# A change to a kernel

A Trainium2 kernel in Tile. Each change is traced through the code before it is run; then its result is given, and at the end why.

## The inputs

From the reference program:

~~~python
D_MODEL = 1024
BATCH = 1
SEQ = 256
DEPTH = 2
CHUNK = 64
Q_BLOCK = 128
N_MIXERS = 4
D_MIX = D_MODEL
GROUP_WIDTH = D_MIX // N_MIXERS
N_HEADS = 4
HEAD_DIM = GROUP_WIDTH // N_HEADS
D_FF = 11 * D_MODEL // 4
CONV_K = 4
SSD_GROUPS = 2
SSD_STATE = 64
ROPE_BASE = 10000.0
RET_DECAY_OFFSET = 5.0
RMS_EPS = 1e-6
N_MOD = 9
FOX_COLS = 3 * GROUP_WIDTH + N_HEADS
MLSTM_COLS = 4 * GROUP_WIDTH + 2 * N_HEADS
RET_COLS = 4 * GROUP_WIDTH
SSD_COLS = 2 * GROUP_WIDTH + 2 * SSD_GROUPS * SSD_STATE + N_HEADS
D_IN_PROJ = FOX_COLS + MLSTM_COLS + RET_COLS + SSD_COLS
kernel_name = 'hybrid_chunk_causal_encoder'
_drawn_inputs = setup_inputs
def setup_inputs(seed: int = 0) -> dict:
    key = jax.random.key(seed)
    ks = jax.random.split(key, 25)
    f32 = jnp.float32
    L, D, W, H = DEPTH, D_MODEL, GROUP_WIDTH, N_HEADS
    def nrm(k, shape, s):
        return s * jax.random.normal(k, shape, f32)
    dt0 = jnp.exp(jax.random.uniform(ks[20], (L, H), f32, math.log(1e-3), math.log(1e-1)))
    return {
        'x': nrm(ks[0], (BATCH, SEQ, D), 1.0),
        'c': nrm(ks[1], (BATCH, D), 1.0),
        'ada_w': nrm(ks[2], (L, D, N_MOD * D), 0.5 * D ** -0.5),
        'ada_b': nrm(ks[3], (L, N_MOD * D), 0.02),
        'norm_g': 1.0 + nrm(ks[4], (L, 3, D), 0.02),
        'ffn1_w13': nrm(ks[5], (L, D, 2 * D_FF), D ** -0.5),
        'ffn1_w2': nrm(ks[6], (L, D_FF, D), D_FF ** -0.5),
        'ffn2_w13': nrm(ks[7], (L, D, 2 * D_FF), D ** -0.5),
        'ffn2_w2': nrm(ks[8], (L, D_FF, D), D_FF ** -0.5),
        'w_in': nrm(ks[9], (L, D, D_IN_PROJ), D ** -0.5),
        'w_out': nrm(ks[10], (L, D_MIX, D), D_MIX ** -0.5),
        'fox_fb': 3.0 + nrm(ks[11], (L, H), 0.5),
        'mlstm_conv_w': nrm(ks[12], (L, CONV_K, 2 * W), CONV_K ** -0.5),
        'mlstm_conv_b': nrm(ks[13], (L, 2 * W), 0.02),
        'mlstm_ib': nrm(ks[14], (L, H), 0.1),
        'mlstm_fb': jnp.linspace(3.0, 6.0, H, dtype=f32)[None, :] + nrm(ks[15], (L, H), 0.1),
        'mlstm_norm_g': 1.0 + nrm(ks[16], (L, W), 0.02),
        'ret_norm_g': 1.0 + nrm(ks[17], (L, W), 0.02),
        'ssd_conv_w': nrm(ks[18], (L, CONV_K, W + 2 * SSD_GROUPS * SSD_STATE), CONV_K ** -0.5),
        'ssd_conv_b': nrm(ks[19], (L, W + 2 * SSD_GROUPS * SSD_STATE), 0.02),
        'ssd_dt_bias': dt0 + jnp.log(-jnp.expm1(-dt0)),
        'ssd_A_log': jnp.log(jax.random.uniform(ks[21], (L, H), f32, 1.0, 16.0)),
        'ssd_D': 1.0 + nrm(ks[22], (L, H), 0.1),
        'ssd_norm_g': 1.0 + nrm(ks[23], (L, W), 0.02),
        'final_g': 1.0 + nrm(ks[24], (D,), 0.02),
    }
def setup_inputs(seed=0):
    import zlib
    import numpy as np
    out = dict(_drawn_inputs(seed))
    spreads = {}
    factors = {'norm_g': 4.983,
     'fox_fb': 3.208,
     'mlstm_conv_b': 64.0,
     'mlstm_ib': 64.0,
     'mlstm_norm_g': 64.0,
     'ret_norm_g': 8.0,
     'ssd_conv_b': 26.286,
     'ssd_A_log': 2.796,
     'ssd_norm_g': 50.181,
     'final_g': 8.172,
     'ssd_D': 8.0}
    for name, (base, spread) in spreads.items():
        noise = np.random.default_rng([zlib.crc32(name.encode()), seed]).standard_normal(out[name].shape)
        drawn = base * np.exp(spread * noise) if base else spread * noise
        out[name] = jnp.asarray(drawn.astype(out[name].dtype))
    for name, factor in factors.items():
        out[name] = (out[name] * factor).astype(out[name].dtype)
    return out
~~~

## The kernel

This version passes the check below. Parts that the changes do not touch are left out, as marked.

~~~python
from contextlib import ExitStack, contextmanager
import numpy as np
import concourse.bass as bass
import concourse.tile as tile
from concourse import mybir
from concourse._compat import with_exitstack
F32 = mybir.dt.float32
F32R = mybir.dt.float32r
AF = mybir.ActivationFunctionType
ALU = mybir.AluOpType
AX = mybir.AxisListType
P = 128
D = 1024
T = 256
L = 2
KT = D // P
NFF = 22
NS = 6
# ... lines 19 to 21 left out
TS = T + 2
# ... lines 23 to 28 left out
C_ADAB, C_NG, C_MW, C_MB, C_SW, C_SB = 0, 72, 96, 112, 116, 132
R_GB, R_AL, R_D, R_MG, R_RG, R_SG = 0, 16, 20, 24, 280, 536
FM = ["sx", "sbc", "mq", "mk", "fq", "fk", "rq", "rk"]
NL, NM = 3, 3
W2_ORDER = ([(k, f) for k in range(NL) for f in range(NFF - NM)]
            + [(k, f) for k in range(NL) for f in range(NFF - NM, NFF)]
# ... lines 35 to 56 stand in the diff
def trunk_kernel(
    ctx: ExitStack,
    tc: tile.TileContext,
    xT_in: bass.AP,
# ... lines 61 to 79 left out
):
# ... lines 81 to 89 left out
    cp = ctx.enter_context(tc.tile_pool(name="cp", bufs=1))
    wp = ctx.enter_context(tc.tile_pool(name="wp", bufs=2))
    hp = ctx.enter_context(tc.tile_pool(name="hp", bufs=1))
    tp = ctx.enter_context(tc.tile_pool(name="tp", bufs=2))
    ps_a = ctx.enter_context(tc.tile_pool(name="ps_a", bufs=4, space=bass.MemoryType.PSUM))
# ... lines 95 to 97 left out
    def in_order():
        traced = nc.cur_bb.bb.instructions
        n = len(traced)
        yield
# ... lines 102 to 108 left out
        return ps_a.tile([P, 512], F32, tag="a", name="pa")
# ... lines 110 to 117 left out
    rot = tab[:, 12, :]
# ... lines 119 to 125 left out
    pool.memset(ap=half, constant=-0.5)
    epsc = cp.tile([P, 1], F32, name="epsc")
    pool.memset(ap=epsc, constant=EPS)
# ... lines 129 to 132 left out
    def silu2_of(v, th):
        act.activation(out=th, in_=v, func=AF.Tanh, scale=0.5)
        dve.scalar_tensor_tensor(out=v, in0=th, scalar=1.0, in1=v, op0=ALU.add, op1=ALU.mult)
    def load_consts(r0):
# ... lines 137 to 141 left out
        pool.memset(ap=crow, constant=0.0)
        sp.dma_start(out=crow[0:1, :], in_=c_in)
        silu2_of(ck, cp.tile([P, KT], F32, name="cth0"))
        return crow
    def spread_c(crow):
        for j in range(2):
# ... lines 148 to 151 left out
            dve.scalar_tensor_tensor(out=cact[:, cs], in0=cact[:, cs], scalar=1.0, in1=o, op0=ALU.add, op1=ALU.mult)
# ... lines 153 to 159 left out
    def load_more():
        sp.dma_start(out=tab[:, 2:], in_=tab_in[:, 2:])
        sp.dma_start(out=fg, in_=fg_in)
        pool.memset(ap=amask1[:, :P], constant=0.0)
        pool.tensor_copy(out=amask1[:, P:], in_=amask)
        for d, v in ((identR, ident), (amaskTR, amaskT), (onesR, ones), (SLR, SL)):
            act.activation(out=d, in_=v, func=AF.Copy)
# ... lines 167 to 170 left out
    def split(raw):
        a, b = raw.shape[1:]
        v = lambda t: t[:, : a * b].rearrange("p (a b) -> p a b", a=a)
        pl, n = wp, NHW
        if spare[0] is not None:
            spare[1] = (spare[1] + 1) % (NHW + NSP)
            if spare[1] >= NHW:
                pl, n = spare[0], NSP
        hi = v(pl.tile([P, HW], F32R, tag="whi", name="whi", bufs=n))
        lo = v(pl.tile([P, HW], F32R, tag="wlo", name="wlo", bufs=n))
        act.activation(out=hi, in_=raw, func=AF.Copy)
        dve.tensor_tensor(out=lo, in0=raw, in1=hi.bitcast(F32), op=ALU.subtract)
        return hi, lo
    def raw_tile():
        return wp.tile([P, HW], F32, tag="raw", name="raw", bufs=NRAW)
    def wload(src, n, a, b):
        out = []
        for i in range(n):
            raw = raw_tile()[:, : a * b]
# ... lines 190 to 257 left out
    bg_pool = [None, 1]
# ... lines 259 to 275 left out
        s.R = s.rows = None
# ... lines 277 to 303 left out
    def stat_end(s):
        stat_sum(s, True)
        v = stat_rs(s.ps)
        def rows():
# ... lines 308 to 310 left out
        v = tp.tile([P, 2], F32, tag="rs", name="rs")
# ... lines 312 to 314 left out
    def stat_R(v, o, pin=False):
# ... lines 316 to 319 left out
        R = tp.tile([P, T], F32, tag="R", name="R", bufs=1)
# ... lines 321 to 338 left out
    def norm_tile(l, i, R, hh, hl, k, split=False):
# ... lines 340 to 343 left out
        def parts():
# ... lines 345 to 350 left out
    def norm_h(s):
        h = norm_alloc()
        for k in range(KT):
            norm_tile(s.l, s.i, s.R, h[0], h[1], k)
        return h
# ... lines 356 to 358 left out
    def first_chunks():
        with tc.tile_pool(name="r0", bufs=R0) as r0, in_order():
            return first_in(r0)
    def first_in(r0):
        def load(src, n):
            raw = r0.tile([P, 2 * D], F32, tag="raw0", name="raw0")[:, :n]
# ... lines 365 to 370 left out
        def row(o):
            rows = r0.tile([P, T], F32, tag="arow", name="arow", bufs=2)
# ... lines 373 to 386 left out
        st = stat_begin()
# ... lines 388 to 395 left out
        rows = row(ao)
        R = stat_R(v, oR)
        c = ada_cols(rows)
        warm_up(*wm, NW[3])
        os = [bank_a() if x < 4 else bank_b() for x in range(NS)]
        for k in range(KT):
            sh, raw = raws[k]
            rv = raw.rearrange("p (n a b) -> p n a b", n=2, b=P)
# ... lines 404 to 425 left out
            if more:
                rows = row(ao)
# ... lines 428 to 438 left out
    def ffn(l, i, w13, w2, st, done=None):
        with tc.tile_pool(name=f"fp{l}{i}", bufs=1) as fp:
# ... lines 441 to 443 left out
    def ffn_in(fp, l, i, w13, w2, st, done):
        sh = fp.tile([P, NFF, T], F32R, tag="sh", name="sh")
        sl = fp.tile([P, NFF, T], F32R, tag="sl", name="sl")
        def gate_out(c, a, g, ba=None, th_bias=None):
            th = tp.tile([P, T], F32, tag="th", name="th")
# ... lines 449 to 462 left out
        if first:
            h, os = st
# ... lines 465 to 469 left out
                v = tp.tile([P, 4], F32, tag="fb", name="fb")
# ... lines 471 to 492 left out
                rows_of[l] = cp.tile([P, NC_ROW], F32, tag="row", name="row", bufs=1)
# ... lines 494 to 502 left out
        st = None
        os = {}
        for n, (k, f) in enumerate(W2_ORDER):
# ... lines 506 to 508 left out
            if f == 0:
                os[k] = bank_a()[:, :T]
            ww = w[n % 16 // 8]
            mm3(os[k], (ww[0][:, n % 8, :], ww[1][:, n % 8, :]), (sh[:, f, :], sl[:, f, :]), f == 0, f == NFF - 1)
# ... lines 513 to 516 left out
            if k == LAG:
                st = done()
            with tc.high_priority(HP):
                resid(l, 3 * i + 2, k, os[k])
                if k >= LAG:
                    for x in range(0 if k == LAG else k, k + 1):
                        pre_tile(st, x)
        return st
    def second_last(l, i, w2, sh, sl):
        sec = 3 * i + 2
        st = stat_begin()
        xg = hp.tile([P, LT, T], F32, tag="u", name="xg", bufs=2)
        y = hp.tile([P, 2, D], F32, tag="u", name="y", bufs=2)
        fr = tp.tile([P, T], F32, tag="fr", name="fr", bufs=1)
        sp.dma_start(out=fr, in_=row_in[l][R_FG:].partition_broadcast(P))
        gr = tp.tile([P, T], F32, tag="gr", name="gr", bufs=1)
        os = {}
        tails = []
        for n, (k, f) in enumerate(W2_LAST):
            if n % 16 == 0:
                w = wload(w2[l, n // 16], 2, 8, P)
                background()
                if n + 16 > LT * NFF:
                    tails.extend(w)
            if k >= LT:
                continue
            if f == 0:
                os[k] = bank_a()[:, :T]
            ww = w[n % 16 // 8]
            mm3(os[k], (ww[0][:, n % 8, :], ww[1][:, n % 8, :]), (sh[:, f, :], sl[:, f, :]), f == 0, f == NFF - 1)
# ... lines 547 to 550 left out
            with tc.high_priority(HP):
                resid(l, sec, k, os[k])
                act.activation(out=xg[:, k, :], in_=xT[:, k, :], func=AF.Copy, scale=fg[:, k:k + 1])
                stat_tile(st, k)
# ... lines 555 to 559 left out
        def turns():
            for k in range(LT, KT):
                c = 8 * sec + k
                pin(pe.matmul(rb[:, (k - LT) * P:(k - LT + 1) * P], lhsT=cond[l][:, c:c + 1].to_broadcast([P, P]), rhs=ident,
                              start=True, stop=True))
            act.activation(out=gr, in_=rb[:, :T], func=AF.Copy)
# ... lines 566 to 571 left out
            stat_sum(st, True)
            pre = tp.tile([P, 2], F32, tag="rs", name="pre")
            act.activation(out=pre, in_=st.ps, func=AF.Identity, scale=1.0 / D, bias=epsc)
            return pre
        off = LT * NFF % 16
        for t in range(2):
            ts = slice(t * P, (t + 1) * P)
            o = bank_a()[:, :T]
            for f in range(NFF):
                if t == 0 and f == LF:
                    pre = turns()
# ... lines 583 to 587 left out
            with tc.high_priority(HP2):
                u = tp.tile([P, T], F32, tag="th", name="lu")
                q = tp.tile([P, T], F32, tag="xr", name="lq")
                v = tp.tile([P, 1], F32, tag="lv", name="lv")
                dve.tensor_tensor(out=u, in0=o, in1=gr, op=ALU.mult)
                dve.tensor_tensor(out=u, in0=u, in1=xt[:, t * T:(t + 1) * T], op=ALU.add)
                dve.tensor_tensor_reduce(out=q, in0=u, in1=u, scale=1.0, scalar=0.0, op0=ALU.mult, op1=ALU.add, accum_out=v)
                dve.scalar_tensor_tensor(out=v, in0=v, scalar=1.0 / D, in1=pre[:, t:t + 1], op0=ALU.mult, op1=ALU.add)
                pool.tensor_tensor(out=v, in0=v, in1=half[:, :1], op=ALU.pow)
                act.activation(out=y[:, t, :512], in_=tok[t], func=AF.Copy, scale=v)
# ... lines 598 to 601 left out
    def conv_silu(mp, o, l, cw, cb, tiles):
        a = mp.tile([P, 2, T], F32, tag="cva", name="cva")
        for j, tl in enumerate(tiles):
            w = lambda q: col[:, l, cw + 4 * tl + q:cw + 4 * tl + q + 1]
            act.activation(out=a[:, j, :], in_=o[:, j, :], func=AF.Identity, scale=w(3),
                           bias=col[:, l, cb + tl:cb + tl + 1])
            for q in range(3):
                d = 3 - q
                dve.scalar_tensor_tensor(out=a[:, j, d:], in0=o[:, j, :T - d], scalar=w(q), in1=a[:, j, d:],
                                         op0=ALU.mult, op1=ALU.add)
        th = mp.tile([P, 2, T], F32, tag="cvt", name="cvt")
        act.activation(out=th, in_=a, func=AF.Tanh, scale=0.5)
        return th, a
    def silu2(o, th, a):
# ... lines 616 to 622 stand in the diff
        h = []
        kz = [mp.tile([P, 4, T], F32, name=f"kz{i}") for i in range(2)]
        bz = mp.tile([P, 2, T], F32, name="bz")
        row = rows_of[l]
# ... lines 627 to 635 left out
            return o
        v = {}
        def proj_first(name):
            w = wload(wfm[l, FM.index(name)], 2, KT, P)
# ... lines 640 to 654 stand in the diff
            src = wtm[l, TM.index(name)].rearrange("p (a b) -> p a b", a=KT)
            os = [bank_a()[:, :n] for t in range(2)]
            for q in range(2):
                raw = raw_tile()[:, : 4 * n].rearrange("p (a b) -> p a b", a=4)
                sp.dma_start(out=raw[:, :, :256], in_=src[:, 4 * q:4 * q + 4])
                if n > 256:
                    sp.dma_start(out=raw[:, :, 256:], in_=wgate[l][:, 4 * q:4 * q + 4])
                wh, wl = split(raw)
                for t in range(2):
                    ts = slice(t * P, (t + 1) * P)
                    for y in range(4):
                        k = 4 * q + y
                        pe.matmul(os[t], lhsT=h[0][:, k, ts], rhs=wh[:, y, :], start=(k == 0), stop=False)
                        pe.matmul(os[t], lhsT=h[0][:, k, ts], rhs=wl[:, y, :], start=False, stop=False)
                        pe.matmul(os[t], lhsT=h[1][:, k, ts], rhs=wh[:, y, :], start=False, stop=(k == KT - 1))
            return os
        def tm_evac(os, tag):
            v = mp.tile([P, 2, 256], F32, tag=tag, name=tag, bufs=2)
            for t in range(2):
                act.activation(out=v[:, t, :], in_=os[t][:, :256], func=AF.Copy)
            return v
        def tm_silu2(os, tag, g=None):
            th = mp.tile([P, 2, 256], F32, tag="cvt", name="tth")
            v = mp.tile([P, 2, 256], F32, tag=tag, name=tag)
            for t in range(2):
                act.activation(out=th[:, t, :], in_=os[t][:, :256], func=AF.Tanh, scale=0.5)
                silu2(v[:, t, :], th[:, t, :], os[t][:, :256])
                if g is not None:
                    pool.tensor_tensor(out=v[:, t, :], in0=v[:, t, :], in1=g, op=ALU.mult)
            return v
        def pad_copy(dst, fn):
            for j in range(2):
                ps = slice(64 * j, 64 * j + 64)
                n = dst.shape[1] // 2
                fn(dst.rearrange("p (n j) t -> p j n t", j=2)[ps, j], ps)
        def to_fm(y):
            o = bank_b()
            for t in range(2):
                for j in range(2):
                    pe.transpose(o[:, j * T + t * P:j * T + (t + 1) * P], y[:, t, j * P:(j + 1) * P], ident)
            return o
        yh = mp.tile([P, 4, 2, T], F32R, tag="yh", name="yh")
        yl = mp.tile([P, 4, 2, T], F32R, tag="yl", name="yl")
        turns = []
        def put_y(m, o):
            h = yh[:, m].rearrange("p a b -> p (a b)")
            act.activation(out=h, in_=o, func=AF.Copy)
            dve.tensor_tensor(out=yl[:, m].rearrange("p a b -> p (a b)"), in0=o, in1=h.bitcast(F32), op=ALU.subtract)
        def pv_tm(pt0, pt1, v):
            o = bank_b()
            for t in range(2):
                for h in range(4):
                    oo = o[:, t * 256 + 64 * h:t * 256 + 64 * h + 64]
                    vs = slice(64 * h, 64 * h + 64)
                    pe.matmul(oo, lhsT=pt0[:, h, t * P:(t + 1) * P], rhs=v[:, 0, vs], start=True, stop=(t == 0))
                    if t == 1:
                        pe.matmul(oo, lhsT=pt1[:, h, :], rhs=v[:, 1, vs], start=False, stop=True)
            return o.rearrange("p (t h d) -> p t h d", t=2, h=4)
        def row_sums(g):
            gpi = mp.tile([P, 4, P], F32, tag="pt1", name="gpi")
            gp, gi = gpi[:, :2], gpi[:, 2:]
            rows = mp.tile([P, 3 * P], F32R, tag="rows", name="rows")
            rt = mp.tile([40, 3 * P], F32R, tag="hsq", name="rt")
            for t in (gpi, rows.bitcast(F32)):
                pool.memset(ap=t, constant=0.0)
# ... lines 720 to 724 left out
            pe.matmul(o[:, :T].rearrange("p (a b) -> p a b", a=2), lhsT=gi[:, 0, :],
                      rhs=ident.unsqueeze(1).to_broadcast([P, 2, P]), start=False, stop=True)
            pe.matmul(o[:, T:T + P], lhsT=gp[:, 1, :], rhs=nU, start=True, stop=False)
            pe.matmul(o[:, T:T + P], lhsT=gi[:, 1, :], rhs=ident, start=False, stop=True)
            act.activation(out=rows[:8], in_=o[:8, :3 * P], func=AF.Copy)
            act.activation(out=rt[32:40], in_=o[32:40, :3 * P], func=AF.Copy)
            dve.tensor_tensor(out=rows[32:40], in0=o[32:40, :3 * P], in1=rt[32:40].bitcast(F32), op=ALU.subtract)
            return rows
        def add_row(o, rows, r, first=True, last=False):
            x = rows[:, :P] if o.shape[-1] == P else rows[:, P:]
            pe.matmul(o, lhsT=selR[:, r:r + 1].to_broadcast([P, P]), rhs=x, start=first, stop=last)
# ... lines 736 to 742 left out
        def p_tiles():
            t = hp.tile([P, KT * TS], F32, tag="u", name="pp", bufs=2)
            return (t[:, :4 * P].rearrange("p (h t) -> p h t", h=4),
                    t[:, 4 * P:4 * P + 4 * T].rearrange("p (h t) -> p h t", h=4))
        def transpose_p(p0, p1):
            pt0 = mp.tile([P, 4, T], F32, tag="pt0", name="pt0")
            pt1 = mp.tile([P, 4, P], F32, tag="pt1", name="pt1")
            for hb in range(2):
                o = bank_b()
                for x in range(2):
                    h = 2 * hb + x
                    pe.transpose(o[:, x * T:x * T + P], p0[:, h, :], ident)
                    pe.transpose(o[:, x * T + P:(x + 1) * T], p1[:, h, :P], ident)
                act.copy(out=pt0[:, 2 * hb:2 * hb + 2, :].rearrange("p h t -> p (h t)"), in_=o)
            o = bank_b()
            for h in range(4):
                pe.transpose(o[:, h * P:(h + 1) * P], p1[:, h, P:], ident)
            act.copy(out=pt1.rearrange("p h t -> p (h t)"), in_=o)
            return pt0, pt1
        def small(n, name):
            return tp.tile([P, n], F32, tag=name, name=name)
        def gates(os):
            z = mp.tile([P, 2, NG], F32, tag="gz", name="gz")
            for t in range(2):
                dve.tensor_tensor(out=z[:, t, :], in0=os[t][:, 256:], in1=rw(R_GB, NG), op=ALU.add)
# ... lines 768 to 770 left out
            e = tp.tile([P, 2, 12], F32, tag="ge", name="ge")
            s = tp.tile([P, 2, 12], F32, tag="gs", name="gs")
            q = tp.tile([P, 2, 12], F32, tag="gq", name="gq")
            dve.scalar_tensor_tensor(out=e, in0=zz, scalar=-1.0, in1=zz, op0=ALU.mult, op1=ALU.min)
            act.activation(out=e, in_=e, func=AF.Exp)
            dve.tensor_scalar(out=s, in0=e, scalar1=2.0, scalar2=None, op0=ALU.add)
# ... lines 777 to 781 left out
            for j in (13, 11, 9, 7, 5, 3):
                dve.scalar_tensor_tensor(out=a, in0=a, scalar=2.0 / j, in1=q, op0=ALU.add, op1=ALU.mult)
            dve.scalar_tensor_tensor(out=a, in0=a, scalar=2.0, in1=s, op0=ALU.add, op1=ALU.mult)
            dve.scalar_tensor_tensor(out=ls[:, :, :12], in0=zz, scalar=0.0, in1=a, op0=ALU.min, op1=ALU.subtract)
            ea = tp.tile([P, 4], F32, tag="gea", name="gea")
            act.activation(out=ea, in_=rw(R_AL, 4), func=AF.Exp)
            la = mp.tile([P, 2, 4], F32, tag="gla", name="gla")
            dt = mp.tile([P, 2, 4], F32, tag="gdt", name="gdt")
            for t in range(2):
                dve.tensor_tensor(out=la[:, t, :], in0=ls[:, t, 8:12], in1=ea, op=ALU.mult)
            dve.tensor_scalar(out=dt, in0=ls[:, :, 8:12], scalar1=-0.25, scalar2=None, op0=ALU.mult)
            pool.tensor_copy(out=ls[:, :, 12:16], in_=z[:, :, 12:16])
            return ls, la, dt
        def head_norm(num, tag, r=None):
            sq = mp.tile([P, 2, 4, 64], F32, tag="hsq", name="hsq")
            act.activation(out=sq, in_=num, func=AF.Square)
            v = small(8, "hv")
            dve.tensor_reduce(out=v, in_=sq.rearrange("p t h d -> p (t h) d"), axis=AX.X, op=ALU.add)
            if r is not None:
# ... lines 801 to 803 left out
            if r is not None:
                dve.tensor_tensor(out=v, in0=v, in1=r, op=ALU.mult)
            return v
        def scale_heads(num, f, gate):
            y = mp.tile([P, 2, 256], F32, tag="y", name="y", bufs=2)
            yv = y.rearrange("p t (h d) -> p (t h) d", h=4)
            dve.tensor_tensor(out=yv, in0=num.rearrange("p t h d -> p (t h) d"),
                              in1=f.unsqueeze(2).to_broadcast([P, 8, 64]), op=ALU.mult)
            dve.scalar_tensor_tensor(out=y, in0=y, scalar=0.5, in1=gate, op0=ALU.mult, op1=ALU.mult)
            return y
        def ssd_front(sx, sc, la, dt):
# ... lines 815 to 817 left out
            dve.tensor_copy(out=lh, in_=la)
            dve.tensor_tensor(out=ll, in0=la, in1=lh.bitcast(F32), op=ALU.subtract)
            tabs = []
            for x, (v, ta, tb) in enumerate(((lh, "pt0", "pt1"), (ll, "t1l", "hsq"))):
                t1 = mp.tile([P, 4, T], F32R, tag=ta, name=f"st1{x}")
                t0 = mp.tile([P, 4, P], F32R, tag=tb, name=f"st0{x}")
                for h in range(4):
                    vs = v[:, :, h:h + 1].bitcast(F32)
# ... lines 826 to 831 stand in the diff
                hs = slice(0, 4) if b == 0 else slice(2 * b - 2, 2 * b)
                ov = o.rearrange("p (h t) -> p h t", t=n)
                mm = []
                for t0, t1 in tabs:
                    mm.append((o, SLR, (t0 if b == 0 else t1)[:, hs, :].rearrange("p h t -> p (h t)")))
                    if b:
                        mm.append((ov[:, :, P:], onesR, t0[:, hs, :]))
                mm.append((ov[:, :, :P], identR, amaskTR.unsqueeze(1).to_broadcast([P, 4 if b == 0 else 2, P])))
# ... lines 840 to 843 left out
            for g in range(2):
                pe.matmul(o0[:, g * T:(g + 1) * T], lhsT=bz[:, g, :P], rhs=sc, start=True, stop=True)
                pe.matmul(o1[:, g * P:(g + 1) * P], lhsT=bz[:, g, P:], rhs=sc[:, P:], start=True, stop=True)
            for g in range(2):
                hs = slice(2 * g, 2 * g + 2)
                dve.tensor_tensor(out=e0[:, hs, :], in0=e0[:, hs, :],
                                  in1=o0[:, g * T:(g + 1) * T].unsqueeze(1).to_broadcast([P, 2, T]), op=ALU.mult)
                dve.tensor_tensor(out=e1[:, hs, :], in0=e1[:, hs, :],
                                  in1=o1[:, g * P:(g + 1) * P].unsqueeze(1).to_broadcast([P, 2, P]), op=ALU.mult)
            ox = bank_b()
            for t in range(2):
                for j in range(2):
                    pe.transpose(ox[:, t * 256 + j * P:t * 256 + (j + 1) * P], sx[:, j, t * P:(t + 1) * P], ident)
            oxv = ox.rearrange("p (x d) -> p x d", d=64)
            v = mp.tile([P, 2, 256], F32, tag="rsin", name="sv")
            dve.tensor_tensor(out=v.rearrange("p t (h d) -> p (t h) d", h=4), in0=oxv,
                              in1=dt.rearrange("p t h -> p (t h)").unsqueeze(2).to_broadcast([P, 8, 64]), op=ALU.mult)
            xd = mp.tile([P, 2, 4, 64], F32, tag="xd", name="xd")
# ... lines 862 to 867 stand in the diff
        def ssd_back(xd, z2):
            y = mp.tile([P, 2, 256], F32, tag="y", name="sy", bufs=2)
            sq = tp.tile([P, T], F32, tag="sq", name="ssq", bufs=3)
            v = small(2, "sv2")
            for t in range(2):
                dve.tensor_tensor(out=y[:, t, :], in0=xd[:, t].rearrange("p h d -> p (h d)"), in1=z2[:, t, :], op=ALU.mult)
                act.activation(out=sq, in_=y[:, t, :], func=AF.Square, accum_out=v[:, t:t + 1])
            rsqrt(v, 1.0 / (16 * 256))
            dve.tensor_scalar(out=v, in0=v, scalar1=0.25, scalar2=None, op0=ALU.mult)
# ... lines 877 to 883 stand in the diff
                pe.matmul(ob[:, 4 * x:4 * x + 4], lhsT=lh, rhs=mlf[:, t, :], start=True, stop=True)
            cum = mp.tile([P, 12], F32, tag="cum", name="cum")
            dve.tensor_copy(out=cum, in_=ob[:, :12])
            p0, p1 = p_tiles()
            m = mp.tile([P, 8], F32, tag="mm", name="mm")
            for b in range(3):
                o = bank_b()
                n = P if b == 0 else T
                for x, h in enumerate(heads_of(b)):
                    add_row(o[:, x * n:(x + 1) * n], arow, 4 + h, True, True)
                for x, h in enumerate(heads_of(b)):
                    if b == 0:
                        dve.tensor_tensor_reduce(out=p0[:, h, :], in0=o[:, x * P:(x + 1) * P], in1=amask, scale=1.0,
                                                 scalar=NEG, op0=ALU.add, op1=ALU.max, accum_out=m[:, h:h + 1])
                    else:
                        dve.tensor_tensor_reduce(out=p1[:, h, :], in0=o[:, x * T:(x + 1) * T], in1=amask1, scale=1.0,
                                                 scalar=NEG, op0=ALU.add, op1=ALU.max, accum_out=m[:, 4 + h:5 + h])
            nm = mp.tile([P, 8], F32, tag="nm", name="nm")
            dve.tensor_scalar(out=m[:, :4], in0=m[:, :4], scalar1=0.0, scalar2=None, op0=ALU.max)
            dve.tensor_tensor(out=m[:, 4:], in0=m[:, 4:], in1=cum[:, 8:], op=ALU.max)
            dve.tensor_scalar(out=nm, in0=m, scalar1=-1.0, scalar2=None, op0=ALU.mult)
            em = mp.tile([P, 8], F32, tag="em", name="em")
            dve.tensor_tensor(out=em, in0=m, in1=cum[:, :8], op=ALU.add)
            act.activation(out=em, in_=em, func=AF.Exp, scale=-1.0)
# ... lines 908 to 913 stand in the diff
                qk_ts(mq, kz[1], b, o)
                for x, h in enumerate(heads_of(b)):
                    pp, n, d = (p0, P, h) if b == 0 else (p1, T, 4 + h)
                    dve.tensor_tensor_reduce(out=pp[:, h, :], in0=pp[:, h, :], in1=o[:, x * n:(x + 1) * n],
                                             scale=1.0 / 32, scalar=0.0, op0=ALU.mult, op1=ALU.add,
                                             accum_out=den[:, d:d + 1])
# ... lines 920 to 928 stand in the diff
            for b in range(3):
                o = bank_b()
                n = P if b == 0 else T
                tsl = slice(0, P) if b == 0 else slice(P, T)
                hs = heads_of(b)
                for x, h in enumerate(hs):
                    add_row(o[:, x * n:(x + 1) * n], arow, h, x == 0)
                for x, h in enumerate(hs):
                    pe.matmul(o[:, x * n:(x + 1) * n], lhsT=fq[:, h // 2, tsl], rhs=kz[0][:, h, :n], start=False,
                              stop=(x == len(hs) - 1))
                for x, h in enumerate(heads_of(b)):
                    pp, n, d, am = (p0, P, h, amask) if b == 0 else (p1, T, 4 + h, amask1)
                    dve.tensor_tensor_reduce(out=pp[:, h, :], in0=o[:, x * n:(x + 1) * n], in1=am, scale=1.0,
                                             scalar=NEG, op0=ALU.add, op1=ALU.max, accum_out=m[:, d:d + 1])
            dve.tensor_scalar(out=m, in0=m, scalar1=-1.0, scalar2=None, op0=ALU.mult)
            for pp, x in ((p0, 0), (p1, 4)):
                for h in range(4):
# ... lines 946 to 962 stand in the diff
            dve.tensor_tensor(out=rs, in0=o2.rearrange("p (a t) -> p a t", a=2), in1=sb, op=ALU.mult)
            dve.tensor_tensor(out=r, in0=r, in1=cb, op=ALU.mult)
            outs(r, rs)
        def ret_front(rq, rv):
            p1, p0 = p_tiles()
            for hb in range(2):
                o = bank_b()
                for x in range(2):
                    h = 2 * hb + x
                    pe.matmul(o[:, x * T:(x + 1) * T], lhsT=kz[0][:, h, :P], rhs=rq[:, h // 2, :], start=True, stop=True)
                hs = slice(2 * hb, 2 * hb + 2)
                dve.tensor_tensor(out=p0[:, hs, :], in0=o.rearrange("p (h t) -> p h t", h=2), in1=dec[:, hs, :], op=ALU.mult)
            o = bank_b()
# ... lines 976 to 1013 stand in the diff
                ps = slice(64 * j, 64 * j + 64)
                silu2(bz[ps, j, :], th[ps, 0, :], a[ps, 0, :])
        def e_v(name):
            v[name] = tm_evac(v["o" + name], "v")
        def e_gates():
            v["gl"], v["la"], v["dt"] = gates(v["omv"])
# ... lines 1020 to 1053 stand in the diff
            for t in range(2):
                act.activation(out=th[:, t, :], in_=v["omo"][t][:, :256], func=AF.Tanh, scale=0.5)
                dve.scalar_tensor_tensor(out=th[:, t, :], in0=th[:, t, :], scalar=1.0, in1=rw(R_MG, 256),
# ... lines 1057 to 1080 stand in the diff
            for z, (wh, wl, m, c) in enumerate(ws):
                mm3(o, (wh, wl), (yh[:, m, c, :], yl[:, m, c, :]), first and z == 0, last and z == len(ws) - 1, skip_group_check=True)
            if ended:
                with tc.high_priority(HP):
                    resid(l, 5, k, o)
                    pre_tile(st, k)
        NB = NP // 2
        banks = [bank_a() for _ in range(NB)]
        for g, grp in enumerate(WO_GROUPS):
# ... lines 1090 to 1098 stand in the diff
        for k in range(NP, KT):
            (wh, wl), = wload(wo[l][:, k * D:(k + 1) * D], 1, KT, P)
            tile(bank_a()[:, :T], [(wh[:, x, :], wl[:, x, :], x // 2, x % 2) for x in range(KT)], k, True, True, True)
        return st
    bg.extend((0, i) for i in range(16, 72))
    bg.extend((1, i) for i in range(72))
# ... lines 1105 to 1107 left out
    st = first_chunks()
    A = lambda l, c: w13a[l * NFF + c - NS]
    B = lambda l, c: w13b[l, c]
    for l in range(L):
        bg_plan(*BG[3 * l])
        st = ffn(l, 0, A, w2a, st, lambda: pre_begin_after(l, 1, 4))
        bg_plan(*BG[3 * l + 1])
        st = mixers(l, st, lambda: pre_begin_after(l, 2, 7))
        bg_plan(*BG[3 * l + 2])
        st = ffn(l, 2, B, w2b, st, None if l == L - 1 else lambda: pre_begin_after(l + 1, 0, 1))
def _tables():
# ... lines 1119 to 1125 left out
    rot = np.zeros((P, P), np.float32)
    for b in range(0, P, 64):
        for i in range(32):
            rot[b + 32 + i, b + i] = -1.0
            rot[b + i, b + 32 + i] = 1.0
# ... lines 1131 to 1134 left out
    tab = np.stack([ident, ones, -U, SL, U, ones, amask, amask.T, cos[:, :P], cos[:, P:], sin[:, :P], sin[:, P:], rot], axis=1)
# ... lines 1136 to 1140 left out
def _layout(i):
# ... lines 1142 to 1160 left out
    at = {"fq": 0, "fk": 256, "fv": 512, "ff": 768, "mq": 772, "mk": 1028, "mv": 1284, "mi": 1540, "mf": 1544,
          "mo": 1548, "rq": 1804, "rk": 2060, "rv": 2316, "rg": 2572, "sz": 2828, "sx": 3084, "sbc": 3340, "sdt": 3596}
# ... lines 1163 to 1168 left out
    first = wo[..., :NP, :].reshape(L, 4, 2, P, NP // 2, 2 * P)[:, WO_GROUPS]
# ... lines 1170 to 1186 left out
def kernel(**inputs):
    import concourse.bacc as _bacc
    import concourse.tile as _tile
    from concourse import mybir as _mybir
    from concourse.bass_utils import run_bass_kernel_spmd as _run
# ... lines 1192 to 1194 left out
    for name in _INS:
        a = laid[name]
        arrays[f"in_{name}_dram"] = a
        args.append(nc.dram_tensor(f"in_{name}_dram", a.shape, _mybir.dt.from_np(a.dtype), kind="ExternalInput").ap())
    args.append(nc.dram_tensor("out_0_dram", (P, 2, D), _mybir.dt.float32, kind="ExternalOutput").ap())
# ... lines 1200 to 1204 left out
~~~

## The check

Each version is built for the chip and then run in the instruction-level simulator with its race detector on. The run must end, and the outputs must be finite and agree with the reference within bounds. A version can fail by a data race, a semaphore race, a deadlock, NaN or inf, wrong values, a read of memory that it has not written, or a refusal by the build. The simulator fills memory that was never written with NaN and refuses most reads of bytes that still belong to an earlier tile. Tile gives a tile its slot at its first write; tiles of one tag take their slots in the order in which the code first writes them, while other ready work may be reordered; a deadlock over slots is found when the kernel is built. The race detector takes semaphore waits and drains, with what follows from them, as order. Queue order serves between TensorE's matmuls and transposes, except in the row-tile case below; on another engine it does not order a compute instruction's write after an earlier compute instruction's read, whatever the distance. It also counts as data races, when nothing orders them, two engines on one PSUM bank and 32-partition quadrant, reads included; two matmuls from different row tiles of one tiling mode into one bank and quadrant; and two Pool instructions in which different Q7 cores both read or both write the same 16 partitions, the cores being counted from each operand's start partition. A wait on an engine's compute instruction covers its earlier compute instructions. Most reads of SBUF or PSUM bytes last written under another tensor's name are refused, padding included.

## Change 1, to the kernel above

~~~diff
--- before.py
+++ after.py
@@ -35,22 +35,24 @@
             + [(k, f) for k in range(NL, KT) for f in range(NFF)])
 LT = KT - 2
 W2_LAST = W2_ORDER[:LT * NFF] + [(k, f) for f in range(NFF) for k in range(LT, KT)]
-WO_GROUPS = ((0, 1), (3, 2))
-WO_TURNS = 1, 4
+WO_GROUPS = ((3, 2), (0, 1))
 NP = 6
 NHW = 4
 NRAW = 4
 NSP = 3
 KS = 6
 KR = 2
-BG = [((16, 16), (2, 0), (6, 13), (3, 6)), ((7, 0), (6, 13)), ((2, 0), (13, 18), (5, 0), (10, 14)), ((2, 0), (13, 18), (5, 0), (10, 14)),
-      ((8, 0), (5, 8)), ((3, 0), (14, 8))]
+BG = [((16, 17), (1, 0), (7, 14), (3, 4)), ((8, 0), (6, 13)), ((2, 0), (13, 18), (5, 0), (10, 14)), ((2, 0), (13, 18), (5, 0), (10, 14)),
+      ((8, 0), (6, 8)), ((3, 0), (14, 8))]
 R0 = 6
+MB = 1
 NW = 11, 0, 2, 6
 HP, HP2 = 30, 100
 LF = 10
-ORDER = """p.rq p.rk clear rq h p.mv gates rk p.sx mv sx p.sbc sbc p.rv p.mq p.mk rows rv ssd p.fk mk mq mlstm p.fq
- ret fq p.fv fk fv p.sz sz fox p.mo foxb mo p.rg ssdb rg""".split()
+ORDER = """p.rq p.rk h clear p.sx p.mv rqe rke rq gates rk p.sbc mv sxe sx sbc p.rv rv p.mq rows ssd ret p.mk ssd mq ret
+ p.sz ssd mk mlstm p.rg sz ssdb p.fk rg mlstm p.fq ssdb fk mlstm p.fv fq mlstm fox p.mo fv fox mo""".split()
+WO_STEPS = {1: "fox", 3: "turn", 5: "turn"}
+RAW = ("rq", "rk", "sx")
 TM = ["mv", "fv", "rv", "sz", "mo", "rg"]
 HW = 1088
 @with_exitstack
@@ -616,7 +618,7 @@
         dve.scalar_tensor_tensor(out=o, in0=th, scalar=1.0, in1=a, op0=ALU.add, op1=ALU.mult)
     def mixers(l, st, done):
         with tc.tile_pool(name=f"mp{l}", bufs=1) as mp:
-            bg_pool[:] = mp, 1
+            bg_pool[:] = mp, MB
             spare[:] = None, 0
             return mixers_in(mp, l, st, done)
     def mixers_in(mp, l, st, done):
@@ -640,15 +642,16 @@
             background()
             os = [bank_a()[:, :TS] for _ in range(2)]
             mm_two(os, w, (st.uh, st.ul), st)
-            return os
-        def first_evac(os, R, tag):
-            r = mp.tile([P, 2, T], F32, tag=tag, name=tag, bufs=2 if tag == "rraw" else 1)
-            b = tp.tile([P, 2], F32, tag="fb", name="fb2")
+            r = mp.tile([P, 2, TS], F32, tag=dict(rq="rawrq", rk="ml", sx="rl")[name], name="raw" + name)
             for j in range(2):
-                act.activation(out=b[:, j:j + 1], in_=os[j][:, T:T + 1], func=AF.Copy)
-                dve.tensor_tensor(out=r[:, j, :], in0=os[j][:, :T], in1=R, op=ALU.mult)
-                act.activation(out=r[:, j, :], in_=r[:, j, :], func=AF.Identity, bias=b[:, j:j + 1])
+                act.activation(out=r[:, j, :], in_=os[j], func=AF.Copy)
             return r
+        def row_scaled(name):
+            r = v["o" + name]
+            dve.tensor_tensor(out=r[:, :, :T], in0=r[:, :, :T], in1=st.R.unsqueeze(1).to_broadcast([P, 2, T]), op=ALU.mult)
+            for j in range(2):
+                act.activation(out=r[:, j, :T], in_=r[:, j, :T], func=AF.Identity, bias=r[:, j, T:T + 1])
+            return r[:, :, :T]
         def proj_tm(name):
             n = 256 + (NG if name == "mv" else 0)
             background()
@@ -826,6 +829,7 @@
                     dve.tensor_scalar(out=t1[:, h, :], in0=U1, scalar1=vs[:, 0], scalar2=None, op0=ALU.mult)
                     dve.tensor_scalar(out=t0[:, h, :], in0=U, scalar1=vs[:, 1], scalar2=None, op0=ALU.mult)
                 tabs.append((t0, t1))
+            yield
             for b in range(3):
                 o = bank_b()
                 n = P if b == 0 else T
@@ -862,6 +866,7 @@
             for t in range(2):
                 dve.tensor_tensor(out=xd[:, t], in0=ox.rearrange("p (t h d) -> p t h d", t=2, h=4)[:, t],
                                   in1=rw(R_D, 4).unsqueeze(2).to_broadcast([P, 4, 64]), op=ALU.mult)
+            yield
             num = pv_tm(e0, e1, v)
             dve.tensor_tensor(out=xd, in0=num, in1=xd, op=ALU.add)
             return xd
@@ -877,7 +882,8 @@
             for t in range(2):
                 dve.scalar_tensor_tensor(out=y[:, t, :], in0=y[:, t, :], scalar=v[:, t:t + 1], in1=rw(R_SG, 256),
                                          op0=ALU.mult, op1=ALU.mult)
-            turns.append((3, y))
+            yield
+            put_y(3, to_fm(y))
         def mlstm_front(mlf, arow, mq, mv):
             ob = bank_b()
             for x, (lh, t) in enumerate(((U, 0), (U, 1), (ones, 0))):
@@ -908,6 +914,7 @@
             for h in range(4):
                 act.activation(out=p0[:, h, :], in_=p0[:, h, :], func=AF.Exp, bias=nm[:, h:h + 1])
                 act.activation(out=p1[:, h, :], in_=p1[:, h, :], func=AF.Exp, bias=nm[:, 4 + h:5 + h])
+            yield
             den = mp.tile([P, 8], F32, tag="den", name="den")
             for b in range(3):
                 o = bank_b()
@@ -920,9 +927,12 @@
             dve.scalar_tensor_tensor(out=den, in0=den, scalar=-1.0, in1=den, op0=ALU.mult, op1=ALU.max)
             dve.tensor_tensor(out=den, in0=den, in1=em, op=ALU.max)
             dve.reciprocal(out=den, in_=den)
-            num = pv_tm(*transpose_p(p0, p1), mv)
+            yield
+            pt = transpose_p(p0, p1)
+            yield
+            num = pv_tm(*pt, mv)
             return num, head_norm(num, "m", den)
-        def fox_front(arow, fq):
+        def fox(arow, fq):
             p0, p1 = p_tiles()
             m = mp.tile([P, 8], F32, tag="fm", name="fm")
             den = mp.tile([P, 8], F32, tag="fden", name="fden")
@@ -946,17 +956,18 @@
                     act.activation(out=pp[:, h, :], in_=pp[:, h, :], func=AF.Exp, bias=m[:, x + h:x + h + 1],
                                    accum_out=den[:, x + h:x + h + 1])
             dve.reciprocal(out=den, in_=den)
-            return p0, p1, den
-        def fox_back(p0, p1, den, fv):
-            num = pv_tm(*transpose_p(p0, p1), fv)
+            yield
+            pt = transpose_p(p0, p1)
+            yield
+            num = pv_tm(*pt, v["fv"])
             y = mp.tile([P, 2, 256], F32, tag="y", name="fy", bufs=2)
             dve.tensor_tensor(out=y.rearrange("p t (h d) -> p (t h) d", h=4), in0=num.rearrange("p t h d -> p (t h) d"),
                               in1=den.unsqueeze(2).to_broadcast([P, 8, 64]), op=ALU.mult)
-            put_y(0, to_fm(y))
+            turns.insert(0, (0, y))
         def rotary(o, outs):
             r = o
             o2 = bank_b()
-            pe.matmul(o2, lhsT=rot, rhs=r.rearrange("p a t -> p (a t)"), start=True, stop=True)
+            pe.matmul(o2.rearrange("p (a t) -> p a t", a=2), lhsT=rot, rhs=r, start=True, stop=True)
             cb = cos.unsqueeze(1).to_broadcast([P, 2, T])
             sb = sin.unsqueeze(1).to_broadcast([P, 2, T])
             rs = mp.tile([P, 2, T], F32, tag="rsin", name="rsin")
@@ -976,38 +987,38 @@
             for h in range(4):
                 pe.matmul(o[:, h * P:(h + 1) * P], lhsT=kz[0][:, h, P:], rhs=rq[:, h // 2, P:], start=True, stop=True)
             dve.tensor_tensor(out=p1, in0=o.rearrange("p (h t) -> p h t", h=4), in1=dec[:, :, :P], op=ALU.mult)
+            yield
             num = pv_tm(p0, p1, rv)
             f = head_norm(num, "r")
             return num, f
+        def copied(o):
+            c = mp.tile([P, 2, T], F32, tag="cin", name="cin")
+            act.activation(out=c, in_=o, func=AF.Copy)
+            return c
         def project(name):
             if name in TM:
                 v["o" + name] = proj_tm(name)
-            elif h:
+            elif name in RAW:
+                v["o" + name] = proj_first(name)
+            else:
                 v["o" + name] = proj_fm(name)
-            else:
-                v["o" + name] = proj_first(name), None
-        def taken(name, tag):
-            o = v["o" + name]
-            return first_evac(o[0], st.R, tag) if isinstance(o, tuple) else o
-        def rotated(name):
-            o = taken(name, "rraw")
-            if isinstance(v["o" + name], tuple):
-                return o
-            r = mp.tile([P, 2, T], F32, tag="rraw", name="rr", bufs=2)
-            act.activation(out=r, in_=o, func=AF.Copy)
-            return r
+        def e_clear():
+            for t in kz + [bz]:
+                pool.memset(ap=t, constant=0.0)
         def e_rq():
             v["rq"] = mp.tile([P, 2, T], F32, tag="q", name="rq", bufs=2)
-            rotary(rotated("rq"), lambda r, rs: dve.tensor_tensor(out=v["rq"], in0=r, in1=rs, op=ALU.add))
+            rotary(v["rqe"], lambda r, rs: dve.tensor_tensor(out=v["rq"], in0=r, in1=rs, op=ALU.add))
         def e_rk():
-            rotary(rotated("rk"), lambda r, rs: pad_copy(
+            rotary(v["rke"], lambda r, rs: pad_copy(
                 kz[0], lambda o, ps: dve.tensor_tensor(out=o, in0=r[ps], in1=rs[ps], op=ALU.add)))
+        def e_scaled(name):
+            v[name + "e"] = row_scaled(name)
         def e_sx():
-            th, a = conv_silu(mp, taken("sx", "rl"), l, C_SW, C_SB, (0, 1))
-            v["sx"] = mp.tile([P, 2, T], F32, tag="rraw", name="sx", bufs=2)
+            th, a = conv_silu(mp, v["sxe"], l, C_SW, C_SB, (0, 1))
+            v["sx"] = mp.tile([P, 2, T], F32, tag="rawrq", name="sx")
             silu2(v["sx"], th, a)
         def e_sbc():
-            th, a = conv_silu(mp, taken("sbc", "ml"), l, C_SW, C_SB, (2, 3))
+            th, a = conv_silu(mp, copied(v["osbc"]), l, C_SW, C_SB, (2, 3))
             v["sc"] = mp.tile([P, T], F32, tag="sc", name="sc")
             silu2(v["sc"], th[:, 1, :], a[:, 1, :])
             for j in range(2):
@@ -1020,34 +1031,32 @@
         def e_rows():
             v["arow"] = row_sums(v["gl"])
         def e_ssd():
-            v["xd"] = ssd_front(v["sx"], v["sc"], v["la"], v["dt"])
+            v["xd"] = yield from ssd_front(v["sx"], v["sc"], v["la"], v["dt"])
         def e_mq():
             v["mq"] = mp.tile([P, 2, T], F32, tag="q", name="mq", bufs=2)
-            silu2(v["mq"], *conv_silu(mp, v["omq"], l, C_MW, C_MB, (0, 1)))
+            silu2(v["mq"], *conv_silu(mp, copied(v["omq"]), l, C_MW, C_MB, (0, 1)))
         def e_mk():
-            th, a = conv_silu(mp, v["omk"], l, C_MW, C_MB, (2, 3))
+            th, a = conv_silu(mp, copied(v["omk"]), l, C_MW, C_MB, (2, 3))
             pad_copy(kz[1], lambda o, ps: silu2(o, th[ps], a[ps]))
         def scaled(num, f, tag):
             v[tag] = mp.tile([P, 2, 4, 64], F32, tag=tag, name=tag)
             dve.tensor_tensor(out=v[tag].rearrange("p t h d -> p (t h) d"), in0=num.rearrange("p t h d -> p (t h) d"),
                               in1=f.unsqueeze(2).to_broadcast([P, 8, 64]), op=ALU.mult)
         def e_ret():
-            scaled(*ret_front(v["rq"], v["rv"]), "rl")
+            scaled(*(yield from ret_front(v["rq"], v["rv"])), "rl")
         def e_mlstm():
-            scaled(*mlstm_front(v["gl"][:, :, 4:8], v["arow"], v["mq"], v["mv"]), "ml")
+            scaled(*(yield from mlstm_front(v["gl"][:, :, 4:8], v["arow"], v["mq"], v["mv"])), "ml")
         def e_fq():
             v["fq"] = mp.tile([P, 2, T], F32, tag="q", name="fq", bufs=2)
             act.activation(out=v["fq"], in_=v["ofq"], func=AF.Copy, scale=0.125)
         def e_fk():
             pad_copy(kz[0], lambda o, ps: act.copy(out=o, in_=v["ofk"][ps]))
         def e_fox():
-            v["fp"] = fox_front(v["arow"], v["fq"])
-        def e_foxb():
-            fox_back(*v["fp"], v["fv"])
+            return fox(v["arow"], v["fq"])
         def e_sz():
             v["z2"] = tm_silu2(v["osz"], "g2")
         def e_ssdb():
-            ssd_back(v["xd"], v["z2"])
+            return ssd_back(v["xd"], v["z2"])
         def e_mo():
             th = mp.tile([P, 2, 256], F32, tag="cvt", name="moth")
             y = mp.tile([P, 2, 256], F32, tag="y", name="my", bufs=2)
@@ -1057,24 +1066,35 @@
                                          op0=ALU.add, op1=ALU.mult)
             dve.scalar_tensor_tensor(out=y, in0=th, scalar=0.5, in1=v["ml"].rearrange("p t h d -> p t (h d)"),
                                      op0=ALU.mult, op1=ALU.mult)
-            put_y(1, to_fm(y))
+            turns.append((1, y))
         def e_rg():
             r2 = tm_silu2(v["org"], "g2", rw(R_RG, 256))
             y = mp.tile([P, 2, 256], F32, tag="y", name="ry", bufs=2)
             dve.scalar_tensor_tensor(out=y, in0=r2, scalar=0.5, in1=v["rl"].rearrange("p t h d -> p t (h d)"),
                                      op0=ALU.mult, op1=ALU.mult)
-            turns.append((2, y))
-        def e_clear():
-            for t in kz + [bz]:
-                pool.memset(ap=t, constant=0.0)
-        parts = dict(clear=e_clear, rq=e_rq, rk=e_rk, sx=e_sx, sbc=e_sbc, mv=lambda: e_v("mv"), rv=lambda: e_v("rv"), fv=lambda: e_v("fv"),
+            put_y(2, to_fm(y))
+        def e_h():
+            with tc.high_priority(HP):
+                h.extend(norm_h(st))
+        parts = dict(rqe=lambda: e_scaled("rq"), rke=lambda: e_scaled("rk"), sxe=lambda: e_scaled("sx"), clear=e_clear, rq=e_rq, rk=e_rk, sx=e_sx, sbc=e_sbc, mv=lambda: e_v("mv"), rv=lambda: e_v("rv"), fv=lambda: e_v("fv"),
                      gates=e_gates, rows=e_rows, ssd=e_ssd, mq=e_mq, mk=e_mk, ret=e_ret, mlstm=e_mlstm, fq=e_fq, fk=e_fk,
-                     fox=e_fox, foxb=e_foxb, sz=e_sz, ssdb=e_ssdb, mo=e_mo, rg=e_rg, h=lambda: h.extend(norm_h(st)))
+                     fox=e_fox, sz=e_sz, ssdb=e_ssdb, mo=e_mo, rg=e_rg, h=e_h)
+        running = {}
+        def step(x):
+            if x not in running:
+                running[x] = parts[x]()
+            if running[x] is not None:
+                next(running[x], None)
+        def e_turn():
+            for m, y in turns:
+                put_y(m, to_fm(y))
+                yield
+        parts["turn"] = e_turn
         for x in ORDER:
             if x.startswith("p."):
                 project(x[2:])
             else:
-                parts[x]()
+                step(x)
         flush(l, 5)
         st = done()
         def tile(o, ws, k, first, last, ended):
@@ -1090,9 +1110,8 @@
             for n in range(NP):
                 if n % 2 == 0:
                     (wh, wl), = wload(wo[l][:, (g * NB + n // 2) * D:(g * NB + n // 2 + 1) * D], 1, 4, 2 * P)
-                if g == 0 and n in WO_TURNS:
-                    m, y = turns.pop(0)
-                    put_y(m, to_fm(y))
+                if g == 0 and n in WO_STEPS:
+                    step(WO_STEPS[n])
                 cs = slice(n % 2 * P, (n % 2 + 1) * P)
                 tile(banks[n % NB][:, n // NB * T:(n // NB + 1) * T],
                      [(wh[:, x, cs], wl[:, x, cs], grp[x // 2], x % 2) for x in range(4)], n, g == 0 and n < NB, g == 1, g == 1)
~~~

### Trace

1. The diff, in order.
- Constants: `WO_GROUPS` swapped to `((3, 2), (0, 1))`, `BG` counts moved, `MB = 1`, new `ORDER`, `WO_STEPS`, `RAW`.
- `proj_first` now evacuates two banks of [P,258] into an mp tile tagged `rawrq`, `ml` or `rl`. `row_scaled` applies R and the bias later.
- `yield`s enter `ssd_front`, `ssd_back`, `mlstm_front`, `fox`, `ret_front`.
- `rotary` feeds the matmul a strided 3-D view.
- `copied` adds tag `cin`; `sx` goes into tag `rawrq`.
- Output turns: ssd and ret call `put_y` during `ORDER`; fox and mlstm go through `turns`. `step` drives everything.

2. Do the generator steps match the number of calls? `ssd` has two yields and needs 3 calls: after `rows`, after `p.mk`, after `p.sz`. `ret` has one yield and 2 calls. `mlstm` has three yields and 4 calls: after `mk`, `rg`, `fk`, `fq`. `ssdb` has one yield and 2 calls. `fox` has two yields: 2 calls in `ORDER`, the third at `WO_STEPS[1]`. `turn` is called at n = 3 and n = 5. Plain parts return None, so `step` stops at `running[x] is not None`. All counts match.

3. Are values assigned before use? `v["xd"]` is set at the third `ssd`, before the first `ssdb`, which also needs `z2` from `sz` just before. `rl` is set at the second `ret`, before `rg`. `ml` is set at the fourth `mlstm`, before `mo`. `v["fv"]` is read in fox's third step, after `fv`. Inside `fox` no local `v` exists, so the closure dict is the one read. This closes.

4. Are yh and yl written before the output matmuls? Group 0 reads m = 3 and 2: `put_y(3, ...)` runs in the second `ssdb` and `put_y(2, ...)` in `rg`. At g = 0, n = 1, fox does `turns.insert(0, (0, y))`, giving [(0, fy), (1, my)]. At n = 3 `put_y(0)` runs; at n = 5 `put_y(1)`. Group 1 begins afterwards and reads 0 and 1. `_layout` indexes the weights by the same `WO_GROUPS`, so weights and y agree. k = 6 and 7 read all four, later still.

5. Can raw tiles lose their bytes through shared tags?
- `rawrq`: raw rq is written at `p.rq`, scaled at `rqe`, last read in `rq`. `sx` takes the slot in `sx`, later.
- `ml`: raw rk is last read in `rk`; the next tile is in the fourth `mlstm`.
- `rl`: raw sx is last read in `sx`; the next is in the second `ret`.
Each holds one live tile. Each successor is fully written before it is read.

6. Is the late scaling the same arithmetic? Before: `os*R`, then the bias from column T. Now columns 0..257 are copied, columns 0..255 are multiplied by `st.R`, and the bias is `r[:, j, T:T + 1]`, column 256, which the multiply leaves alone. The copy reads column 257 too; `mm_two` is left out, but it receives os views of exactly TS and u operands whose width is left out, so nothing printed shows a gap.

7. `p.sx` now runs after `h` and reads `st.uh, st.ul`. Could h take their slots? `norm_alloc` and the u allocation are left out. Indirect evidence: tag `u` has 2 buffers, and `p_tiles` takes one of KT*TS while h is live for later projections. The passing code does this in ssd and ret before `p.fk`. Two h tiles in `u` would already have blocked it. The size KT*TS fits uh/ul. So u holds uh/ul, and h lives elsewhere. The first `p_tiles` write is in `ret`, after `p.sx`. R (bufs 1) stays for `sxe`; no other R is printed within mixers before `done()`.

8. Tag `u` under interleaving: ret's pp is written in `ret` step 1 and last read in step 2. ssd's e tiles (allocation left out) are last read in ssd step 3. mlstm's pp is first written after both. Fox's pp follows mlstm step 3, the last reader of mlstm's. At most two are live, so a release never waits on a later instruction.

9. Single-buffer mp tags across yields.
- `pt0`, `pt1`, `t1l`, `hsq` hold the ssd tables from step 1 to step 2. Between come `ret` step 1 and `p.mk`, neither of which touches them. `hsq` is next used in `ret` step 2, after ssd step 2.
- mlstm's pt0/pt1 span step 3 to step 4; only `p.fv` and `fq` intervene. Fox's pt0/pt1 come after and are read at n = 1.
- `rsin` holds `sv` from ssd step 2 to 3; both rotaries are earlier.
- `g2`: z2 is last read in the first `ssdb`; `rg` reuses it afterwards.
- `cvt`: sx, sbc, mq, mk, sz, rg, mo are each complete before the next.

10. Two-buffer tags. `y`: sy and ry are both live until the second `ssdb`, then my and fy. Two at a time. `v`: mv is last read in mlstm step 4, and `fv` is written later; rv ended at `ret`. `q`: rq ended in `ret` step 1, mq in mlstm step 2, before `fq`.

11. PSUM `ps_a` has 4 slots. Raw projections free theirs at once. Counting even 2 banks per `proj_fm`: at `p.sbc` omv + osbc = 4; at `p.mk` 4; at `p.sz` omk + osz = 4; at `p.rg` osz + org = 4; at `p.fk` org + ofk = 4; at `p.fq` 4; at `p.fv` ofq + ofv = 4; at `p.mo` ofv + omo = 4. Never 5. No bank_b tile printed crosses a yield, since `ox` is consumed into v and xd before the second one.

12. `kz[0]`: cleared, written by `rk`, read by `ret` step 1, rewritten by `fk`, read by `fox`. `kz[1]`: `mk`, then mlstm step 2. `bz` is cleared before `sbc`. Tile orders these by dependency.

13. Operands: the `rotary` output is 2×256 fp32 = 512 columns, one bank, with rhs steps of 258 elements inside one partition. The Trainium skill's PSUM page allows 512 fp32 per matmul. ScalarE reading PSUM in `copied` is legal. Pool gets no PSUM operand.

14. Space: `rraw` gives back 2 × 2048 B; `rawrq` takes 2064, `cin` 2048, `rl` and `ml` 16 more each. Net +48 B before padding; the total cannot be formed.

15. `BG`: the first plan still has 27 calls and 35 chunks (17+0+14+4). The mixer plans have 14 calls, matching 14 projections, with chunk totals 13 and 8 unchanged. `flush(l, 5)` stays. Its body is left out.

16. Weighing: the riskiest new access is `p.sx` reading uh/ul after `h` is built, closed by `p_tiles` sharing the two-slot `u` while h is live. Next are the tables held across ssd's first yield, closed by `hsq` not being reused until `ret` step 2. The forecast is that the version passes, with residual doubt about the left-out helpers and space.

Verdict before the run: it passes the check (chance of passing: 84 in 100).

### Result

The version passed the check. It also gave the right result on a Trainium2 chip.

## Why change 1 passed

A near version deadlocked:

~~~text
DeadlockException: Deadlock detected!
Tile row_7610 (needed by I-7611, InstDMACopy from kernel.py::496) is waiting for a slot of tag 'row' (without tag= or offset=, a tile's tag is its name) of pool 'cp' (bufs=1); all of that tag's slots are held by row_1020.
Tile gpi_3273 (needed by I-3276, InstMemset from kernel.py::90) is waiting for a slot of tag 'pt1' of pool 'mp0' (bufs=1); all of that tag's slots are held by st00_3254.
Tile g2_3735 (needed by I-3737, InstTensorScalarPtr from kernel.py::618) is waiting for a slot of tag 'g2' (without tag= or offset=, a tile's tag is its name) of pool 'mp0' (bufs=1); all of that tag's slots are held by g2_3649.
[cut]
~~~

From that version to this one:

~~~diff
--- before.py
+++ after.py
@@ -50,5 +50,5 @@
 HP, HP2 = 30, 100
 LF = 10
-ORDER = """p.rq p.rk h clear p.sx p.mv rqe rke rq gates rk p.sbc mv sxe sx sbc p.rv rv p.mq ssd rows ret p.mk ssd mq ret
+ORDER = """p.rq p.rk h clear p.sx p.mv rqe rke rq gates rk p.sbc mv sxe sx sbc p.rv rv p.mq rows ssd ret p.mk ssd mq ret
  p.sz ssd mk mlstm p.rg sz ssdb p.fk rg mlstm p.fq ssdb fk mlstm p.fv fq mlstm fox p.mo fv fox mo""".split()
 WO_STEPS = {1: "fox", 3: "turn", 5: "turn"}
~~~

The easiest place to break is the new `yield` in `ssd_front` after `tabs.append((t0, t1))`. It leaves four tables in one-buffer tags, `"pt0", "pt1"` and `"t1l", "hsq"`, until the second `ssd` step, whose matmuls read them. Whatever runs between and needs those tags has to wait for these matmuls, which deadlocks if they in turn wait for it. `row_sums` needs two of them: `gpi` has `tag="pt1"` and `rt` has `tag="hsq"`.

The `ORDER` text `rows ssd ret p.mk ssd` avoids this. `rows` has traced all its uses of the two tags before the tables exist, and between the two `ssd` steps only the first `ret` step and `p.mk` run, which use neither tag. In `ret`, `head_norm` takes `hsq` only in the second step.

The near version had `ssd rows ret`. Its message names the pair: `gpi_3273` waits for `pt1`, held by `st00_3254`. Those table readers come later in the code. What makes that wait a cycle is not named; likely it is the `row_sums` PSUM tile, ordered before the `bank_b()` tiles of the second `ssd` step. The `row` and `g2` lines are likely downstream.

The rule, from the account of Tile under "The check" and the message: tiles of one tag are first written in code order, and a slot must be released before its next tile. The near version was refused at build, so nothing reached a chip; this version ran correctly there.

The trace in hindsight. Step 9 decided it, with the uses between `ssd` steps 1 and 2 listed correctly; but it never names `row_sums`, the other user of `pt1` and `hsq`, so the role of `rows` standing first went unseen.

Step 10 is false: "sy and ry are both live until the second `ssdb`". `ry` ends inside `e_rg` at `put_y(2, to_fm(y))`; only `sy` lasts to the second `ssdb`. The limit of two still holds.

Step 7 is also wrong that the passing code takes `p_tiles` in "ssd and ret before `p.fk`": the old `ORDER` has `ret` after `p.fk` and `p.fq`, and the allocation inside `ssd_front` is left out. `mlstm` and `ret` do take `p_tiles` before the later `p.fv`, so its point that `h` is still live there holds. Step 7 guessed where `uh`, `ul` and `h` live, and step 16 rested its riskiest access on that guess. Steps 6, 11, 14 and 15 also touched left-out lines. The pass settles that slots, space and the background plan work, not the guessed placement.

To carry over. When a `yield` splits a function that holds one-buffer tiles, list every part that the order string runs before the resume and check its tags, helper functions such as `row_sums` included, against the tiles still to be read.
